# A change to a kernel

A Trainium2 kernel in raw Bass for eight cores. Each change is traced through the code before it is run; then its result is given, and at the end why.

## The inputs

From the reference program:

~~~python
D_MODEL = 1024
BATCH = 4
SEQ = 4096
DEPTH = 1
MIX_WIDTH = D_MODEL
CONV_WIDTH = MIX_WIDTH // 2
CONV_KERNEL = 31
GM_WIDTH = MIX_WIDTH - CONV_WIDTH
GM_HEADS = 8
GM_HEAD_DIM = GM_WIDTH // GM_HEADS
CHUNK = 128
IN_COLS = 2 * CONV_WIDTH + 2 * GM_WIDTH
MEM_LEN = 256
XA_HEADS = 4
XA_HEAD_DIM = D_MODEL // XA_HEADS
FFN_HIDDEN = ((8 * D_MODEL // 3 + 255) // 256) * 256
RMS_EPS = 1e-6
LN_EPS = 1e-5
def setup_inputs(seed: int = 0) -> dict:
    key = jax.random.key(seed)
    ks = jax.random.split(key, 24)
    f32 = jnp.float32
    def nrm(k, shape, scale):
        return jax.random.normal(k, shape, f32) * scale
    def gain(k, n):
        return jnp.ones((n,), f32) + 0.05 * jax.random.normal(k, (n,), f32)
    return {
        "x": nrm(ks[0], (BATCH, SEQ, D_MODEL), 1.0),
        "mem": nrm(ks[1], (BATCH, MEM_LEN, D_MODEL), 1.0),
        "norm_mix_g": gain(ks[2], D_MODEL),
        "w_in": nrm(ks[3], (D_MODEL, IN_COLS), D_MODEL ** -0.5),
        "b_in": nrm(ks[4], (IN_COLS,), 0.02),
        "conv_w": nrm(ks[5], (CONV_KERNEL, CONV_WIDTH), CONV_KERNEL ** -0.5),
        "conv_b": nrm(ks[6], (CONV_WIDTH,), 0.02),
        "conv_ln_g": gain(ks[7], CONV_WIDTH),
        "conv_ln_b": nrm(ks[8], (CONV_WIDTH,), 0.02),
        "gm_ln_g": gain(ks[9], GM_WIDTH),
        "gm_ln_b": nrm(ks[10], (GM_WIDTH,), 0.02),
        "gm_w_s": nrm(ks[11], (GM_HEADS, CHUNK, CHUNK), CHUNK ** -0.5),
        "gm_b_s": jnp.ones((GM_HEADS, CHUNK), f32) + 0.1 * jax.random.normal(ks[12], (GM_HEADS, CHUNK), f32),
        "w_out": nrm(ks[13], (MIX_WIDTH, D_MODEL), MIX_WIDTH ** -0.5),
        "norm_xa_g": gain(ks[14], D_MODEL),
        "mem_norm_g": gain(ks[15], D_MODEL),
        "xa_wq": nrm(ks[16], (D_MODEL, D_MODEL), D_MODEL ** -0.5),
        "xa_wkv": nrm(ks[17], (D_MODEL, 2 * D_MODEL), D_MODEL ** -0.5),
        "xa_wo": nrm(ks[18], (D_MODEL, D_MODEL), D_MODEL ** -0.5),
        "norm_ffn_g": gain(ks[19], D_MODEL),
        "ffn_w_gate_up": nrm(ks[20], (D_MODEL, 2 * FFN_HIDDEN), D_MODEL ** -0.5),
        "ffn_w_down": nrm(ks[21], (FFN_HIDDEN, D_MODEL), FFN_HIDDEN ** -0.5),
        "final_norm_g": gain(ks[22], D_MODEL),
    }
~~~

## The kernel

This version passes the check below. Parts that the changes do not touch are left out, as marked.

~~~python
import numpy as np
import concourse.bass as bass
import concourse.mybir as mybir
from concourse.bass_utils import run_bass_kernel_spmd
F32 = mybir.dt.float32
BF16 = mybir.dt.bfloat16
AF = mybir.ActivationFunctionType
ALU = mybir.AluOpType
NCORES = 8
D = 1024
TOK = 2048
NSUB = TOK // 128
MEM = 256
HID = 2816
FFN_GROUPS = [(0, 6), (6, 6), (12, 5), (17, 5)]
GMAX = 6
NT1 = TOK // 512
KCONV = 31
RMS_EPS = 1e-6
LN_EPS = 1e-5
SCALE = 256 ** -0.5
HEADS = 4
NT2 = TOK // 512
STEPS = [(gi, t) for gi in range(len(FFN_GROUPS)) for t in range(NT2)]
def following(i, r):
    if i + 1 == len(STEPS):
        return None
    if i + 2 == len(STEPS):
        return {1: 0, 2: 1, 4: 2, 5: 3, 6: 4}.get(r)
    return r if r < FFN_GROUPS[STEPS[i + 1][0]][1] else None
class Flag:
    def __init__(self, nc, name, tables):
        self.sem = nc.alloc_semaphore(name)
        self.n = 0
        self.known = tables.get(name, {})
        self.at = {}
        tables[name] = self.at
    def hit(self, *key):
        self.n += 1
        self.at[key] = self.n
        return 1
    def count(self, *key):
        return self.known.get(key, 1)
class Bank:
    def __init__(self, nc, i, half):
        self.half = half
        self.t = half[:, (i % 4) * 512:(i % 4 + 1) * 512]
        self.full = nc.alloc_semaphore("bank%d_full" % i)
        self.out = nc.alloc_semaphore("bank%d_out" % i)
        self.n = 0
    def f32(self, n=512):
        return self.t[:, 0:n]
    def b16(self):
        return self.t.bitcast(BF16)
class Ring:
    def __init__(self, banks):
        self.banks = banks
        self.i = 0
        self.where = {}
    def take(self, *key):
        b = self.banks[self.i % len(self.banks)]
        self.i += 1
        self.where[key] = (b, b.n)
        b.n += 1
        return self.where[key]
    def take4(self, *key):
        self.i = (self.i + 3) // 4 * 4
        return [self.take(*key, j) for j in range(4)]
    def find(self, *key):
        return self.where[key]
class Ctx:
    pass
def rows_landed(eng, k, n):
    eng.wait_ge(k.tr_hs[n % 4], 16 * (n // 4 + 1))
def early3(g):
    return {NSUB - 5: (0,), NSUB - 4: (1, 2), NSUB - 3: (3,)}.get(g, ())
def weights_landed(eng, k, g):
    eng.wait_ge(k.tr_P[g % 2], 16 * (g // 2 + 1))
KB = 1024
def declare(nc, tables):
    k = Ctx()
    def din(name, shape):
        return nc.dram_tensor(name, list(shape), F32, kind="ExternalInput").ap()
    k.x_d = din("x", [TOK, D])
    k.xh_d = din("xh", [32, D])
    k.mem_d = din("mem", [MEM, D])
    k.w_in_d = din("w_in", [D, 2048])
    k.w_out_d = din("w_out", [D, D])
    k.wqT_d = din("wqT", [D, D])
    k.wkv_d = din("xa_wkv", [D, 2 * D])
    k.wo_d = din("xa_wo", [D, D])
    k.wgu_d = din("ffn_w_gate_up", [D, 2 * HID])
    k.wd_d = din("ffn_w_down", [HID, D])
    k.g_mix_d = din("norm_mix_g", [D])
    k.g_xa_d = din("norm_xa_g", [D])
    k.g_ffn_d = din("norm_ffn_g", [D])
    k.g_fin_d = din("final_norm_g", [D])
    k.g_mem_d = din("mem_norm_g", [D])
    k.bv_d = din("bv", [512])
    k.vec_d = din("vec", [128, 40])
    k.tz_d = din("tz", [128, 4, 32, 2, 32])
    k.wst_d = din("wst", [128, 8, 128])
    k.mask_d = din("maskT", [128, 8, 128])
    k.bs_d = din("bs_rep", [128, 4, 128])
    k.ident_d = din("ident", [128, 128])
    k.out_d = nc.dram_tensor("out", [TOK, D], F32, kind="ExternalOutput").ap()
    def load(name):
        return nc.alloc_semaphore("ld_" + name)
    k.ld_ident, k.ld_vec, k.ld_gb1, k.ld_bs, k.ld_bv = (load(n) for n in ("ident", "vec", "gb1", "bs", "bv"))
    k.ld_x = [load("x%d" % g) for g in range(NSUB)]
    k.ld_xh, k.ld_wst, k.ld_mask = load("xh"), load("wst"), load("mask")
    k.ld_win = {n: load("win_" + n) for n in ("a0", "a1", "g0", "g1", "uv")}
    k.ld_tz = [load("tz%d" % i) for i in range(2)]
    k.ld_wout = load("wout")
    k.ld_wk, k.ld_wv, k.ld_wq, k.ld_wo = load("wk"), load("wv"), load("wq"), load("wo")
    k.ld_msb, k.ld_gbm, k.ld_gb2, k.ld_gb3, k.ld_gbf = (load(n) for n in ("msb", "gbm", "gb2", "gb3", "gbf"))
    k.ld_wg = [load("wg%d" % i) for i in range(4)]
    k.ld_wu = [load("wu%d" % i) for i in range(4)]
    k.ld_wd = [load("wd%d" % i) for i in range(4)]
    k.st_out = [nc.alloc_semaphore("st_out%d" % i) for i in range(4)]
    k.st_last = nc.alloc_semaphore("st_last")
    k.tr_hs = [nc.alloc_semaphore("tr_hs%d" % i) for i in range(4)]
    k.tr_P = [nc.alloc_semaphore("tr_P%d" % i) for i in range(2)]
    def flag(name):
        return Flag(nc, name, tables)
    k.ones, k.wsT, k.kc = flag("ones_made"), flag("wsT_made"), flag("kc_made")
    k.zero, k.tbd_p, k.tbd_v = flag("toeplitz_zeroed"), flag("toeplitz_by_pool"), flag("toeplitz_by_dve")
    k.stat, k.lnr, k.rstd = flag("sum_of_squares"), flag("log_mean_square"), flag("rstd_ready")
    k.hs = flag("scaled_rows")
    k.sigh, k.axh = flag("halo_sigmoid"), flag("halo_glu")
    k.aT = flag("glu_transposed")
    k.y, k.ysq = flag("conv_plus_bias"), flag("conv_squared")
    k.gv, k.bn, k.mv = flag("gelu_v"), flag("v_partial_moments"), flag("v_moments")
    k.lnv, k.rsv, k.vh = flag("v_log_variance"), flag("v_rstd"), flag("v_normal")
    k.lmean, k.lln, k.lrstd = flag("ln_mean"), flag("ln_log_variance"), flag("ln_rstd")
    k.sub, k.tt, k.app = flag("ln_centred"), flag("ln_scaled"), flag("ln_applied")
    k.mixg = flag("mix_gm")
    k.mx, k.ex, k.rc, k.pn = flag("row_maximum"), flag("exponentials"), flag("one_over_sum"), flag("attention_rows")
    k.yo = flag("output_rows")
    k.half = flag("half_mean_square")
    halves = [nc.alloc_psum_tensor("ps%s" % n, [128, 2048], F32) for n in "AB"]
    k.banks = [Bank(nc, i, halves[i // 4]) for i in range(8)]
    k.r1 = Ring(k.banks)
    k.r2 = Ring(k.banks)
    k.rs, k.ro, k.rb = Ring(k.banks[0:4]), Ring(k.banks[4:8]), Ring(k.banks[4:8])
    def tile(name, at, shape, dt):
        size = int(np.prod(shape[1:])) * (4 if dt == F32 else 2)
        assert at + size <= 229368 and at % 32 == 0, (name, at)
        return nc.alloc_sbuf_tensor_at("sb_" + name, list(shape), dt, offset=at)
    k.h = tile("h", 16512, [128, NSUB, D], F32)
    p = 16512 + 64 * KB
    k.identb = tile("identb", p, [128, 128], BF16)
    k.ones_b = tile("ones_b", p + 256, [128, 128], BF16)
    k.vec = tile("vec", p + 512, [128, 40], F32)
    k.stat_t = tile("stat", p + 672, [128, 4, NSUB], F32)
    k.lnr_t = tile("lnr", p + 928, [128, 4, NSUB], F32)
    k.rstd_t = tile("rstd", p + 1184, [128, 4, NSUB], F32)
    k.stath = tile("stath", p + 1440, [128, 12], F32)
    k.bn_t = [tile("bn%d" % i, p + 1504 + 96 * i, [128, 4, 6], F32) for i in range(2)]
    k.mv_t = [tile("mv%d" % i, p + 1696 + 32 * i, [128, 4, 2], F32) for i in range(2)]
    k.lnv_t = [tile("lnv%d" % i, p + 1760 + 32 * i, [128, 4], F32) for i in range(2)]
    k.rsv_t = [tile("rsv%d" % i, p + 1824 + 32 * i, [128, 4], F32) for i in range(2)]
    SM = p + 1888
    R0 = SM + 192
    R1, R2, R3, R4, R5 = R0 + 32 * KB, R0 + 48 * KB, R0 + 64 * KB, R0 + 72 * KB, R0 + 104 * KB
    R6 = R5 + 16 * KB + 256
    k.hnT1 = tile("hnT1", R0, [128, 8, TOK], BF16)
    k.w_uv = tile("w_uv", R1, [128, 8, D], BF16)
    k.w_glu = tile("w_glu", R2, [128, 8, D], BF16)
    k.tc = tile("tc", R3, [128, 2, 32, 2, 32], BF16)
    k.tbd = [tile("tbd%d" % i, R4 + 16 * KB * i, [128, 32, 2, 128], BF16) for i in range(2)]
    k.xhalo = tile("xhalo", R4 + 16 * KB, [128, D], F32)
    k.wst_f = tile("wst_f", R4 + 20 * KB, [128, 8, 128], F32)
    k.mask_f = tile("mask_f", R4 + 24 * KB, [128, 8, 128], F32)
    k.hsh = tile("hsh", R4 + 28 * KB, [128, D], BF16)
    k.aTT = tile("aTT", R5, [128, 4, 65, 32], BF16)
    k.yT = tile("yT", R5, [128, 4, 65 * 32], BF16)
    k.junk1 = tile("junk1", R6, [128, D], BF16)
    k.hs1 = [tile("hs1_%d" % i, R6 + 2 * KB + 2 * KB * i, [128, D], BF16) for i in range(2)]
    k.gb1 = tile("gb1", R6 + 6 * KB, [128, D], F32)
    k.sig_t = [tile("sig%d" % i, R6 + 10 * KB + KB * i, [128, 512], BF16) for i in range(2)]
    k.a_t = [tile("a%d" % i, R6 + 12 * KB + KB * i, [128, 512], BF16) for i in range(2)]
    k.hnTh = tile("hnTh", R6 + 14 * KB, [128, 8, 32], BF16)
    k.wsT_t = tile("wsT", R6 + 14 * KB + 512, [128, 8, 128], BF16)
    k.kc_t = tile("kc", R6 + 16 * KB + 512, [128, 4, 128], F32)
    k.bv = tile("bv", R6 + 18 * KB + 512, [128, 512], F32)
    k.sigh_t = tile("sigh", R6 + 20 * KB + 512, [128, 4, 32], BF16)
    k.ah_t = tile("ah", R6 + 20 * KB + 768, [128, 4, 32], BF16)
    k.ytmp = [tile("ytmp%d" % i, R6 + 10 * KB + 2 * KB * i, [128, 512], F32) for i in range(2)]
    k.gz = [tile("gz%d" % i, R6 + 6 * KB + 2 * KB * i, [128, 512], F32) for i in range(2)]
    k.gv_t = tile("gv", R3, [128, 8, 512], BF16)
    k.u_t = tile("u", R6 + 10 * KB, [128, 4, 512], BF16)
    k.tgm = [tile("tgm%d" % i, R6 + 2 * KB + 2 * KB * i, [128, 512], F32) for i in range(2)]
    k.w_out = tile("w_out", R4, [128, 8, D], BF16)
    k.gm_t = tile("gm", R4 + 16 * KB, [128, 4, TOK], BF16)
    k.ysq_t = [tile("ysq%d" % i, R2 + 4 * KB * i, [128, 4, 512], BF16) for i in range(2)]
    k.lnm = [tile("ln_mean%d" % i, R2 + 8 * KB + 2 * KB * i, [128, 512], F32) for i in range(2)]
    k.lns = [tile("ln_rstd%d" % i, R2 + 12 * KB + 2 * KB * i, [128, 512], F32) for i in range(2)]
    k.t1 = [tile("t1_%d" % i, R0 + 16 * KB + 4 * KB * i, [128, 512], F32) for i in range(4)]
    k.wk = tile("wk", R0, [128, 8, D], BF16)
    k.wv = tile("wv", R0 + 16 * KB, [128, 8, D], BF16)
    k.wqT = tile("wqT", R1, [128, 8, D], BF16)
    k.wo = tile("wo", R2, [128, 8, D], BF16)
    k.msb = tile("msb", R3, [128, 2, D], F32)
    k.KT = tile("KT", R4 + 44 * KB, [128, 8, MEM], BF16)
    k.VT = tile("VT", R0 + 68 * KB, [128, 8, MEM], BF16)
    k.A_t = tile("A", R0, [128, 8, D], BF16)
    k.B_t = tile("B", R0 + 16 * KB, [128, 8, D], BF16)
    k.gbm = tile("gbm", R6 + 10 * KB, [128, D], F32)
    k.mnT = tile("mnT", R6 + 10 * KB, [128, 8, MEM], BF16)
    k.hs2 = [tile("hs2_%d" % i, R6 + 10 * KB + 2 * KB * i, [128, D], BF16) for i in range(4)]
    k.junk2 = tile("junk2", R6, [128, D], BF16)
    k.gb2 = tile("gb2", R6 + 2 * KB, [128, D], F32)
    k.hnT2 = [tile("hnT2_%d" % i, R4 + 36 * KB + 2 * KB * i, [128, 8, 128], BF16) for i in range(4)]
    k.PT = [tile("PT%d" % i, R4 + 44 * KB + 2 * KB * i, [128, 8, 128], BF16) for i in range(2)]
    k.P = [tile("P%d" % i, R6 + 6 * KB + 2 * KB * i, [128, HEADS, MEM], BF16) for i in range(2)]
    k.nmax_t = [tile("nmax%d" % i, SM + 32 * i, [128, HEADS], F32) for i in range(2)]
    k.den_t = [tile("den%d" % i, SM + 64 + 32 * i, [128, HEADS], F32) for i in range(2)]
    k.rden_t = [tile("rden%d" % i, SM + 128 + 32 * i, [128, HEADS], F32) for i in range(2)]
    k.wg = [tile("wg0", R4, [128, 8, GMAX * 128], BF16), None]
    k.wu = [tile("wu0", R4 + 12 * KB, [128, 8, GMAX * 128], BF16), None]
    k.wd = [tile("wd0", R4 + 24 * KB, [128, GMAX, D], BF16), None]
    k.hnT3 = tile("hnT3", R0 + 36 * KB, [128, 8, TOK], BF16)
    k.wg[1] = tile("wg1", R0, [128, 8, GMAX * 128], BF16)
    k.wu[1] = tile("wu1", R0 + 12 * KB, [128, 8, GMAX * 128], BF16)
    k.wd[1] = tile("wd1", R0 + 24 * KB, [128, GMAX, D], BF16)
    k.gb3 = tile("gb3", R0 + 68 * KB, [128, D], F32)
    k.gbf = tile("gbf", R6 + 2 * KB, [128, D], F32)
    k.junk3 = k.junk2
    k.hs3 = k.hs2
    k.yb = [tile("yb%d" % j, R4 + 4 * KB * j, [128, D], F32) for j in range(4)]
    k.sgb = [tile("sg%d" % i, R6 + 6 * KB + 2 * KB * i, [128, 512], F32) for i in range(2)]
# ... lines 233 to 235 left out
    def rows(g):
        sp.dma_start(out=k.h[:, g, :], in_=k.x_d[g * 128:(g + 1) * 128, :]).then_inc(k.ld_x[g], 16)
# ... lines 238 to 263 left out
    def rows_transposed2(g):
        sp.wait_ge(k.hs.sem, k.hs.count(1, g))
        if g >= 4:
            for hf in range(2):
                b, n = k.rs.find("S", g - 4, hf)
                sp.wait_ge(b.full, n + 1)
        sp.dma_start_transpose(out=k.hnT2[g % 4][:], in_=k.hs2[(g + 2) % 4][:]).then_inc(k.tr_hs[g % 4], 16)
    def rows_transposed3(g):
        sp.wait_ge(k.hs.sem, k.hs.count(2, g))
        sp.dma_start_transpose(out=k.hnT3[:, :, g * 128:(g + 1) * 128],
                               in_=k.hs3[(g + 2) % 4][:]).then_inc(k.tr_hs[g % 4], 16)
    def weights_transposed(g):
        sp.wait_ge(k.pn.sem, k.pn.count(g))
        if g >= 2:
            for hf in range(2):
                b, n = k.ro.find("O", g - 2, hf)
                sp.wait_ge(b.full, n + 1)
        sp.dma_start_transpose(out=k.PT[g % 2][:],
                               in_=k.P[g % 2][:].rearrange("p h m -> p (h m)")).then_inc(k.tr_P[g % 2], 16)
# ... lines 283 to 311 left out
def load_group(pool, k, gi):
    c0, G = FFN_GROUPS[gi]
    bi = gi % 2
    wgu = k.wgu_d.rearrange("(k p) n -> p k n", p=128)
    pool.dma_start(out=k.wg[bi][:, :, 0:G * 128], in_=wgu[:, :, c0 * 128:(c0 + G) * 128]).then_inc(k.ld_wg[gi], 16)
    pool.dma_start(out=k.wu[bi][:, :, 0:G * 128],
                   in_=wgu[:, :, HID + c0 * 128:HID + (c0 + G) * 128]).then_inc(k.ld_wu[gi], 16)
    pool.dma_start(out=k.wd[bi][:, 0:G, :],
                   in_=k.wd_d[c0 * 128:(c0 + G) * 128, :].rearrange("(g p) n -> p g n", p=128)).then_inc(k.ld_wd[gi], 16)
def expand(eng, k, flag, ch):
    for q in range(4):
        if q > 0:
            eng.wait_ge(flag.sem, flag.count(ch, q - 1))
        i = eng.tensor_copy(out=k.tbd[ch % 2][32 * q:32 * q + 32, :, :, 32 * q:32 * q + 32],
                            in_=k.tc[32 * q:32 * q + 32, ch % 2, :, :, :])
        i.then_inc(flag.sem, flag.hit(ch, q))
def pool_program(pool, k):
    w_in_v = k.w_in_d.rearrange("(k p) n -> p k n", p=128)
# ... lines 330 to 356 left out
    def conv_squares(t):
        pool.wait_ge(k.y.sem, k.y.count(3, t))
        if t >= 2:
            b, n = k.r1.find("Eq", t - 2)
            pool.wait_ge(b.full, n + 1)
        for c in range(4):
            src = k.yT[:, c, 32 + 512 * t:32 + 512 * (t + 1)]
            i = pool.tensor_tensor(out=k.ysq_t[t % 2][:, c, :], in0=src, in1=src, op=ALU.mult)
            i.then_inc(k.ysq.sem, k.ysq.hit(t, c))
    def mixed(t):
        for c in range(4):
            b, n = k.r1.find("mix", t, c)
            pool.wait_ge(b.out, n + 1)
            b, n = k.r1.find("u", t, c)
            pool.wait_ge(b.out, n + 1)
            i = pool.tensor_tensor(out=k.gm_t[:, c, 512 * t:512 * (t + 1)], in0=k.tgm[c % 2][:], in1=k.u_t[:, c, :],
                                   op=ALU.mult)
            i.then_inc(k.mixg.sem, k.mixg.hit(t, c))
    conv_squares(0)
# ... lines 376 to 404 left out
def pe_program(pe, k):
    def group(b, n, out, pairs):
        if n:
            pe.wait_ge(b.out, n)
        m = len(pairs)
        for j, (l, r) in enumerate(pairs):
            i = pe.matmul(out, lhsT=l, rhs=r, start=(j == 0), stop=(j == m - 1))
        i.then_inc(b.full, 1)
    def transposes(ring, key, src):
        b, n = ring.take(*key)
        if n:
            pe.wait_ge(b.out, n)
        pv = b.b16()
        for c in range(len(src)):
            i = pe.transpose(out=pv[:, c * 128:(c + 1) * 128], in_=src[c], identity=k.identb[:])
        i.then_inc(b.full, 1)
    def made(ring, *key):
        b, n = ring.find(*key)
        pe.wait_ge(b.out, n + 1)
    def rows(hs):
        return [hs[:, c * 128:(c + 1) * 128] for c in range(8)]
    def A1(t, s):
        g = 4 * t + s
        pe.wait_ge(k.hs.sem, k.hs.count(0, g))
        transposes(k.r1, ("A1", g), rows(k.hs1[g % 2]))
    def hn1(q, t):
        return k.hnT1[:, q, 512 * t:512 * (t + 1)]
    def glu_gate(t, c):
        pe.wait_ge(k.ld_win["g%d" % (c // 2)], 16)
        b, n = k.r1.take("glu", t, "g", c)
        group(b, n, b.f32(), [(k.w_glu[:, q, 512 + c * 128:512 + (c + 1) * 128], hn1(q, t)) for q in range(8)])
    def glu_value(t, c):
        pe.wait_ge(k.ld_win["a%d" % (c // 2)], 16)
        b, n = k.r1.take("glu", t, "a", c)
        group(b, n, b.f32(), [(k.w_glu[:, q, c * 128:(c + 1) * 128], hn1(q, t)) for q in range(8)])
    def halo():
        made(k.r1, "halo")
        for nm, c0 in (("g", 512), ("a", 0)):
            b, n = k.r1.take("haloglu", nm)
            if n:
                pe.wait_ge(b.out, n)
            for c in range(4):
                for q in range(8):
                    i = pe.matmul(b.t[:, c * 32:(c + 1) * 32], lhsT=k.w_glu[:, q, c0 + c * 128:c0 + (c + 1) * 128],
                                  rhs=k.hnTh[:, q, :], start=(q == 0), stop=(q == 7))
            i.then_inc(b.full, 1)
# ... lines 451 to 511 left out
    def v(t):
        for s in range(4):
            b, n = k.r1.take("v", t, s)
            at = 512 * t + 128 * s
            group(b, n, b.f32(), [(k.hnT1[:, q, at:at + 128], k.w_uv[:, q, 512:1024]) for q in range(8)])
    def u(t):
        for c in range(4):
            b, n = k.r1.take("u", t, c)
            group(b, n, b.f32(), [(k.w_uv[:, q, c * 128:(c + 1) * 128], hn1(q, t)) for q in range(8)])
    def mix(t):
# ... lines 522 to 525 left out
        for s in range(4):
            b, n = four[s]
            pe.wait_ge(k.vh.sem, k.vh.count(t, s))
            for hd in range(8):
                i = pe.matmul(b.t[(hd % 2) * 64:(hd % 2 + 1) * 64, (hd // 2) * 128:(hd // 2 + 1) * 128],
                              lhsT=k.gv_t[:, 4 * (t % 2) + s, hd * 64:(hd + 1) * 64], rhs=k.wsT_t[:, hd, :],
                              start=True, stop=True)
            i.then_inc(b.full, 1)
    def conv_sums(t):
        pe.wait_ge(k.y.sem, k.y.count(3, t))
        b, n = k.r1.take("Es", t)
        group(b, n, b.f32(), [(k.ones_b[:], k.yT[:, c, 32 + 512 * t:32 + 512 * (t + 1)]) for c in range(4)])
        pe.wait_ge(k.ysq.sem, k.ysq.count(t, 3))
        b, n = k.r1.take("Eq", t)
        group(b, n, b.f32(), [(k.ones_b[:], k.ysq_t[t % 2][:, c, :]) for c in range(4)])
    def project(t, s):
        pe.wait_ge(k.app.sem, k.app.count(t, 3))
        pe.wait_ge(k.mixg.sem, k.mixg.count(t, 3))
        pe.wait_ge(k.ld_wout, 16)
        at = 512 * t + 128 * s
        for hf in range(2):
            b, n = k.r1.take("W", t, s, hf)
            group(b, n, b.f32(), [(k.yT[:, q, 32 + at:32 + at + 128] if q < 4 else k.gm_t[:, q - 4, at:at + 128],
                                   k.w_out[:, q, hf * 512:(hf + 1) * 512]) for q in range(8)])
# ... lines 550 to 589 left out
    def memory(nm, w):
        for j in range(4):
            b, n = k.r2.take(nm, j)
            if n:
                pe.wait_ge(b.out, n)
            for dc in (2 * j, 2 * j + 1):
                for q in range(8):
                    i = pe.matmul(b.t[:, (dc % 2) * MEM:(dc % 2 + 1) * MEM], lhsT=w[:, q, dc * 128:(dc + 1) * 128],
                                  rhs=k.mnT[:, q, :], start=(q == 0), stop=(q == 7))
            i.then_inc(b.full, 1)
    def gate_up(i, c):
        gi, t = STEPS[i]
        bi = gi % 2
        for nm, w in (("G", k.wg[bi]), ("U", k.wu[bi])):
            b, n = k.r2.take(nm, i, c)
            group(b, n, b.f32(), [(w[:, q, c * 128:(c + 1) * 128], k.hnT3[:, q, t * 512:(t + 1) * 512])
                                  for q in range(8)])
# ... lines 607 to 623 left out
    def scores(g):
        rows_landed(pe, k, g)
        for hf in range(2):
            b, n = k.rs.take("S", g, hf)
            group(b, n, b.f32(), [(k.hnT2[g % 4][:, q, :], k.A_t[:, q, hf * 512:(hf + 1) * 512]) for q in range(8)])
    def output(g):
        weights_landed(pe, k, g)
        for hf in range(2):
            b, n = k.ro.take("O", g, hf)
            group(b, n, b.f32(), [(k.PT[g % 2][:, j, :], k.B_t[:, j, hf * 512:(hf + 1) * 512]) for j in range(8)])
# ... lines 634 to 665 left out
    for i, (gi, t) in enumerate(STEPS):
        G = FFN_GROUPS[gi][1]
# ... lines 668 to 686 left out
def act_program(act, k):
    def bias(i):
        return k.vec[:, i:i + 1]
    def full(ring, *key):
        b, n = ring.find(*key)
        act.wait_ge(b.full, n + 1)
        return b
    def out(ring, *key):
        b, n = ring.find(*key)
        act.wait_ge(b.out, n + 1)
    def squares(si, g, junk):
        act.wait_ge(k.stat.sem, k.stat.n)
        i = act.activation(out=junk[:], in_=k.h[:, g, :], func=AF.Square, accum_out=k.stat_t[:, si, g:g + 1])
        i.then_inc(k.stat.sem, k.stat.hit(si, g))
    def finish(si, lo, hi):
        act.wait_ge(k.stat.sem, k.stat.count(si, hi - 1))
        i = act.activation(out=k.lnr_t[:, si, lo:hi], in_=k.stat_t[:, si, lo:hi], func=AF.Ln, scale=1.0 / D, bias=RMS_EPS)
        i.then_inc(k.lnr.sem, k.lnr.hit(si, hi))
        act.wait_ge(k.lnr.sem, k.lnr.count(si, hi))
        i = act.activation(out=k.rstd_t[:, si, lo:hi], in_=k.lnr_t[:, si, lo:hi], func=AF.Exp, scale=-0.5)
        i.then_inc(k.rstd.sem, k.rstd.hit(si, hi))
    def finish_h(lo, n, key, np_=128):
        act.wait_ge(k.stat.sem, k.stat.count(key))
        i = act.activation(out=k.stath[0:np_, 4 + lo:4 + lo + n], in_=k.stath[0:np_, lo:lo + n], func=AF.Ln, scale=1.0 / D,
                           bias=RMS_EPS)
        i.then_inc(k.lnr.sem, k.lnr.hit(key))
        act.wait_ge(k.lnr.sem, k.lnr.count(key))
        i = act.activation(out=k.stath[0:np_, 8 + lo:8 + lo + n], in_=k.stath[0:np_, 4 + lo:4 + lo + n], func=AF.Exp, scale=-0.5)
        i.then_inc(k.rstd.sem, k.rstd.hit(key))
    def stats1(t):
        if t == 0:
            half_stats1(0)
            half_stats1(2)
        else:
            for s in range(4):
                act.wait_ge(k.ld_x[4 * t + s], 16)
                squares(0, 4 * t + s, k.junk1)
            finish(0, 4 * t, 4 * t + 4)
    def half_stats1(g):
        for s in range(2):
            act.wait_ge(k.ld_x[g + s], 16)
            squares(0, g + s, k.junk1)
        finish(0, g, g + 2)
    def sigmoid(t, c):
        if c >= 2:
            out(k.r1, "glu", t, "a", c - 2)
        elif t > 0:
            out(k.r1, "glu", t - 1, "a", c + 2)
        b = full(k.r1, "glu", t, "g", c)
        i = act.activation(out=k.sig_t[c % 2][:], in_=b.f32(), func=AF.Sigmoid, bias=bias(4 + c))
        i.then_inc(b.out, 1)
    stats1(0)
    act.wait_ge(k.ld_vec, 16)
    sigmoid(0, 0)
    sigmoid(0, 1)
    half_stats1(4)
    sigmoid(0, 2)
    half_stats1(6)
    sigmoid(0, 3)
    stats1(2)
    act.wait_ge(k.ld_xh, 16)
    act.wait_ge(k.stat.sem, k.stat.n)
    i = act.activation(out=k.junk1[0:32, :], in_=k.xhalo[0:32, :], func=AF.Square, accum_out=k.stath[0:32, 0:1])
    i.then_inc(k.stat.sem, k.stat.hit("halo"))
    finish_h(0, 1, "halo", 32)
    for t in range(1, NT1):
        for c in range(4):
            sigmoid(t, c)
            if t == 2 and c == 0:
                b = full(k.r1, "haloglu", "g")
                for j in range(4):
                    i = act.activation(out=k.sigh_t[:, j, :], in_=b.t[:, j * 32:(j + 1) * 32], func=AF.Sigmoid,
                                       bias=bias(4 + j))
                    if j < 3:
                        i.then_inc(k.sigh.sem, k.sigh.hit(j))
                    else:
                        i.then_inc(b.out, 1)
            if t + 2 < NT1:
                act.wait_ge(k.ld_x[4 * t + 8 + c], 16)
                squares(0, 4 * t + 8 + c, k.junk1)
        if t + 2 < NT1:
            finish(0, 4 * t + 8, 4 * t + 12)
    for ch in range(4):
        for t in range(NT1):
            out(k.r1, "C", ch, t)
            i = act.activation(out=k.yT[:, ch, 32 + 512 * t:32 + 512 * (t + 1)], in_=k.ytmp[(4 * ch + t) % 2][:],
                               func=AF.Identity, bias=bias(16 + ch))
            i.then_inc(k.y.sem, k.y.hit(ch, t))
    def gelu_v(t):
        for s in range(4):
            out(k.r1, "v", t, s)
            if t >= 2:
                full(k.r1, "mix", t - 2, s)
            elif t == 0 and s == 0:
                act.wait_ge(k.tbd_v.sem, k.tbd_v.count(3, 3))
            i = act.activation(out=k.gv_t[:, 4 * (t % 2) + s, :], in_=k.gz[s % 2][:], func=AF.Gelu_apprx_tanh)
            i.then_inc(k.gv.sem, k.gv.hit(t, s))
    def gelu_u(t):
        for c in range(4):
            b = full(k.r1, "u", t, c)
            if t > 0:
                act.wait_ge(k.mixg.sem, k.mixg.count(t - 1, c))
            elif c == 0:
                act.wait_ge(k.y.sem, k.y.count(3, 3))
            i = act.activation(out=k.u_t[:, c, :], in_=b.f32(), func=AF.Gelu_apprx_tanh, bias=bias(8 + c))
            i.then_inc(b.out, 1)
    def rstd_v(t):
        act.wait_ge(k.mv.sem, k.mv.count(t, 3))
        if t >= 2:
            act.wait_ge(k.vh.sem, k.vh.count(t - 2, 3))
        i = act.activation(out=k.lnv_t[t % 2][:], in_=k.mv_t[t % 2][:, :, 1], func=AF.Ln, bias=LN_EPS)
        i.then_inc(k.lnv.sem, k.lnv.hit(t))
        act.wait_ge(k.lnv.sem, k.lnv.count(t))
        i = act.activation(out=k.rsv_t[t % 2][:], in_=k.lnv_t[t % 2][:], func=AF.Exp, scale=-0.5)
        i.then_inc(k.rsv.sem, k.rsv.hit(t))
    def ln_moments(t):
        b = full(k.r1, "Es", t)
        if t >= 2:
            act.wait_ge(k.tt.sem, k.tt.count(t - 2, 3))
        else:
            full(k.r1, "glu", NT1 - 1, "a", 3)
        i = act.activation(out=k.lnm[t % 2][:], in_=b.f32(), func=AF.Copy, scale=1.0 / 512)
        i.then_inc(k.lmean.sem, k.lmean.hit(t))
        i = act.activation(out=k.lns[t % 2][:], in_=b.f32(), func=AF.Square, scale=1.0 / 512)
        i.then_inc(b.out, 1)
    def ln_rstd(t):
        out(k.r1, "Eq", t)
        i = act.activation(out=k.lns[t % 2][:], in_=k.lns[t % 2][:], func=AF.Ln, bias=LN_EPS)
        i.then_inc(k.lln.sem, k.lln.hit(t))
        act.wait_ge(k.lln.sem, k.lln.count(t))
        i = act.activation(out=k.lns[t % 2][:], in_=k.lns[t % 2][:], func=AF.Exp, scale=-0.5)
        i.then_inc(k.lrstd.sem, k.lrstd.hit(t))
    def ln_apply(t):
        for c in range(4):
            act.wait_ge(k.tt.sem, k.tt.count(t, c))
            i = act.activation(out=k.yT[:, c, 32 + 512 * t:32 + 512 * (t + 1)], in_=k.t1[c][:], func=AF.Silu,
                               scale=bias(20 + c), bias=bias(24 + c))
            i.then_inc(k.app.sem, k.app.hit(t, c))
    def squares_mix(t, lo=0, hi=4):
        for s in range(lo, hi):
            out(k.r1, "W", t, s, 0)
            out(k.r1, "W", t, s, 1)
            squares(1, 4 * t + s, k.junk1)
    gelu_v(0)
    rstd_v(0)
    gelu_u(0)
    gelu_v(1)
    rstd_v(1)
    gelu_u(1)
    ln_moments(0)
    gelu_v(2)
    rstd_v(2)
    ln_rstd(0)
    gelu_u(2)
    ln_moments(1)
    gelu_v(3)
    ln_apply(0)
    rstd_v(3)
    ln_rstd(1)
    gelu_u(3)
    ln_apply(1)
    squares_mix(0)
    ln_moments(2)
    ln_rstd(2)
    finish(1, 0, 4)
    ln_apply(2)
    squares_mix(1, 0, 3)
    ln_moments(3)
    squares_mix(1, 3)
    ln_rstd(3)
    finish(1, 4, 8)
    ln_apply(3)
    act.wait_ge(k.ld_msb, 16)
    for mc in range(2):
        act.wait_ge(k.stat.sem, k.stat.n)
        i = act.activation(out=k.junk1[:], in_=k.msb[:, mc, :], func=AF.Square, accum_out=k.stath[:, 2 + mc:3 + mc])
        i.then_inc(k.stat.sem, k.stat.hit("mem" if mc else "mem0"))
    finish_h(2, 2, "mem")
    squares_mix(2)
    finish(1, 8, 12)
    squares_mix(3, 0, 2)
    for mc in range(2):
        b = full(k.r1, "mem", mc)
        i = act.activation(out=k.mnT[:, :, mc * 128:(mc + 1) * 128], in_=b.b16().rearrange("p (c t) -> p c t", c=8),
                           func=AF.Copy)
        i.then_inc(b.out, 1)
    squares_mix(3, 2)
    finish(1, 12, 16)
    for j in range(4):
        b = full(k.r2, "KT", j)
        i = act.activation(out=k.KT[:, 2 * j:2 * j + 2, :], in_=b.f32().rearrange("p (c m) -> p c m", c=2), func=AF.Copy)
        i.then_inc(b.out, 1)
    for q in range(8):
        b = full(k.r2, "A", q, 0)
        act.activation(out=k.A_t[:, q, 0:512], in_=b.f32(), func=AF.Copy, scale=SCALE).then_inc(b.out, 1)
    def exponentials(g):
        for hd in range(HEADS):
            b, n = k.rs.find("S", g, hd // 2)
            act.wait_ge(k.mx.sem, k.mx.count(g, hd // 2))
            if g >= 2 and hd == 0:
                act.wait_ge(k.pn.sem, k.pn.count(g - 2))
                weights_landed(act, k, g - 2)
            i = act.activation(out=k.P[g % 2][:, hd, :], in_=b.t[:, (hd % 2) * MEM:(hd % 2 + 1) * MEM], func=AF.Exp,
                               bias=k.nmax_t[g % 2][:, hd:hd + 1], accum_out=k.den_t[g % 2][:, hd:hd + 1])
            if hd % 2 == 0:
                i.then_inc(k.ex.sem, k.ex.hit(g, hd))
            else:
                i.then_inc(b.out, 1)
    def squares_out(g):
        out(k.ro, "O", g, 0)
        out(k.ro, "O", g, 1)
        squares(2, g, k.junk2)
        if g % 4 == 3:
            finish(2, g - 3, g + 1)
    exponentials(0)
    for j in range(8):
        b = full(k.rb, "B", j, 0)
        act.activation(out=k.B_t[:, j, 0:512], in_=b.f32(), func=AF.Copy).then_inc(b.out, 1)
    exponentials(1)
    for g in range(NSUB):
        if g + 2 < NSUB:
            exponentials(g + 2)
        squares_out(g)
    order = [(i, c) for i in range(len(STEPS)) for c in range(FFN_GROUPS[STEPS[i][0]][1])]
    def gate(i, c):
        m = order.index((i, c))
        b = full(k.r2, "G", i, c)
        if m >= 2:
            out(k.r2, "U", *order[m - 2])
        act.activation(out=k.sgb[m % 2][:], in_=b.f32(), func=AF.Silu).then_inc(b.out, 1)
    def last_stats(g):
        i, s = len(STEPS) - NT2 + g // 4, g % 4
        out(k.r2, "DN", i, s, 0)
        out(k.r2, "DN", i, s, 1)
        squares(3, g, k.junk3)
    def last_row_stats():
        g = NSUB - 1
        out(k.r2, "DN", len(STEPS) - 1, 3, 0)
        act.wait_ge(k.stat.sem, k.stat.n)
        i = act.activation(out=k.junk3[:, 0:512], in_=k.h[:, g, 0:512], func=AF.Square, accum_out=k.stath[:, 0:1])
        i.then_inc(k.stat.sem, k.stat.hit("first_half"))
        act.wait_ge(k.stat.sem, k.stat.count("first_half"))
        i = act.activation(out=k.stath[:, 1:2], in_=k.stath[:, 0:1], func=AF.Copy, scale=1.0 / D, bias=RMS_EPS)
        i.then_inc(k.half.sem, k.half.hit())
        out(k.r2, "DN", len(STEPS) - 1, 3, 1)
        i = act.activation(out=k.junk3[:, 512:1024], in_=k.h[:, g, 512:1024], func=AF.Square,
                           accum_out=k.stat_t[:, 3, g:g + 1])
        i.then_inc(k.stat.sem, k.stat.hit(3, g))
        act.wait_ge(k.half.sem, k.half.count())
        act.wait_ge(k.stat.sem, k.stat.count(3, g))
        i = act.activation(out=k.lnr_t[:, 3, g:g + 1], in_=k.stat_t[:, 3, g:g + 1], func=AF.Ln, scale=1.0 / D,
                           bias=k.stath[:, 1:2])
        i.then_inc(k.lnr.sem, k.lnr.hit(3, g + 1))
        act.wait_ge(k.lnr.sem, k.lnr.count(3, g + 1))
        i = act.activation(out=k.rstd_t[:, 3, g:g + 1], in_=k.lnr_t[:, 3, g:g + 1], func=AF.Exp, scale=-0.5)
        i.then_inc(k.rstd.sem, k.rstd.hit(3, g + 1))
    for c in range(6):
# ... lines 944 to 960 left out
def dve_program(dve, k):
    def bias(i):
        return k.vec[:, i:i + 1]
    def full(ring, *key):
        b, n = ring.find(*key)
        dve.wait_ge(b.full, n + 1)
        return b
    def out(ring, *key):
        b, n = ring.find(*key)
        dve.wait_ge(b.out, n + 1)
    dve.wait_ge(k.ld_gb1, 16)
    def scaled1(g):
        dve.wait_ge(k.rstd.sem, k.rstd.count(0, g // 2 * 2 + 2 if g < 8 else g // 4 * 4 + 4))
        if g >= 2:
            full(k.r1, "A1", g - 2)
        i = dve.scalar_tensor_tensor(out=k.hs1[g % 2][:], in0=k.h[:, g, :], scalar=k.rstd_t[:, 0, g:g + 1],
                                     in1=k.gb1[:], op0=ALU.mult, op1=ALU.mult)
        i.then_inc(k.hs.sem, k.hs.hit(0, g))
    def transposed1(g):
        b = full(k.r1, "A1", g)
        i = dve.tensor_copy(out=k.hnT1[:, :, g * 128:(g + 1) * 128].bitcast(F32),
                            in_=b.f32().rearrange("p (c t) -> p c t", c=8))
        i.then_inc(b.out, 1)
    def glu(t, c):
# ... lines 985 to 988 left out
        elif t > 0:
            dve.wait_ge(k.aT.sem, k.aT.count(t - 1, c + 2))
        i = dve.scalar_tensor_tensor(out=k.a_t[c % 2][:], in0=b.f32(), scalar=bias(c), in1=k.sig_t[c % 2][:],
                                     op0=ALU.add, op1=ALU.mult)
        i.then_inc(b.out, 1)
        out(k.r1, "glu", t, "a", c)
# ... lines 995 to 997 left out
    def halo_rows():
        dve.wait_ge(k.rstd.sem, k.rstd.count("halo"))
        i = dve.scalar_tensor_tensor(out=k.hsh[0:32, :], in0=k.xhalo[0:32, :], scalar=k.stath[0:32, 8:9],
                                     in1=k.gb1[0:32, :], op0=ALU.mult, op1=ALU.mult)
        i.then_inc(k.hs.sem, k.hs.hit("halo"))
    def halo_transposed():
        b = full(k.r1, "halo")
        i = dve.tensor_copy(out=k.hnTh[:].rearrange("p c t -> p (c t)").bitcast(F32), in_=b.f32(128))
        i.then_inc(b.out, 1)
    def halo_glu():
# ... lines 1008 to 1010 left out
        for c in range(4):
            i = dve.scalar_tensor_tensor(out=k.ah_t[:, c, :], in0=b.t[:, c * 32:(c + 1) * 32], scalar=bias(c),
                                         in1=k.sigh_t[:, c, :], op0=ALU.add, op1=ALU.mult)
            if c < 3:
                i.then_inc(k.axh.sem, k.axh.hit(c))
# ... lines 1016 to 1018 left out
        dve.wait_ge(k.axh.sem, k.axh.count(2))
        i = dve.tensor_scalar(out=k.ah_t[:], in0=k.ah_t[:], scalar1=k.vec[:, 36:37], scalar2=None, op0=ALU.mult)
        i.then_inc(k.axh.sem, k.axh.hit("masked"))
        dve.wait_ge(k.axh.sem, k.axh.count("masked"))
# ... lines 1023 to 1045 left out
    for t in range(1, NT1):
        nxt = 4 * t + 4
        more = t + 1 < NT1
        for c in range(4):
# ... lines 1050 to 1055 left out
                transposed1(nxt + 2)
                transposed1(nxt + 3)
            if t == 1 and c == 2:
                halo_rows()
            glu(t, c)
            if c == 0 and more:
                scaled1(nxt + 1)
                transposed1(nxt)
            if c == 1 and more:
                scaled1(nxt + 2)
            if t == 1 and c == 0:
                dve.wait_ge(k.ld_wst, 16)
                dve.wait_ge(k.ld_mask, 16)
                i = dve.tensor_tensor(out=k.wsT_t[:], in0=k.wst_f[:], in1=k.mask_f[:], op=ALU.mult)
                i.then_inc(k.wsT.sem, k.wsT.hit())
            if t == 1 and c == 3:
                halo_transposed()
            if t == 2 and c == 0:
                halo_glu()
            if t == 2 and c == 2:
                dve.wait_ge(k.ld_bs, 16)
                b = full(k.r1, "rowsum")
                for j in range(4):
                    i = dve.scalar_tensor_tensor(out=k.kc_t[:, j, :], in0=b.t[:, j * 128:(j + 1) * 128],
                                                 scalar=bias(32 + j), in1=k.kc_t[:, j, :], op0=ALU.mult, op1=ALU.add)
                    if j < 3:
                        i.then_inc(k.kc.sem, k.kc.hit(j))
                    else:
                        i.then_inc(b.out, 1)
    dve.wait_ge(k.aT.sem, k.aT.count(NT1 - 1, 3))
    for ch in range(4):
        for t in range(NT1):
            if t == 0:
                for j in range(4):
                    b = full(k.r1, "C", ch, j)
            m = 4 * ch + t
            if m >= 2:
                dve.wait_ge(k.y.sem, k.y.count((m - 2) // 4, (m - 2) % 4))
            b, n = k.r1.find("C", ch, t)
            i = dve.transpose(out=k.ytmp[m % 2][:].rearrange("p (b t) -> p b t", t=32),
                              in_=b.half[:].rearrange("p (r b) -> p b r", b=64)[:, 16 * t:16 * t + 16, :])
            i.then_inc(b.out, 1)
        if ch < 2:
            if ch == 0:
                dve.wait_ge(k.ld_tz[1], 16)
            expand(dve, k, k.tbd_v, ch + 2)
    def v_rows(t):
        for s in range(4):
            b = full(k.r1, "v", t, s)
            if s >= 2:
                dve.wait_ge(k.gv.sem, k.gv.count(t, s - 2))
            elif t > 0:
                dve.wait_ge(k.gv.sem, k.gv.count(t - 1, s + 2))
            i = dve.tensor_tensor(out=k.gz[s % 2][:], in0=b.f32(), in1=k.bv[:], op=ALU.add)
            i.then_inc(b.out, 1)
            if s > 0:
                v_moments(t, s - 1)
        v_moments(t, 3)
    def v_moments(t, s):
        dve.wait_ge(k.gv.sem, k.gv.count(t, s))
        if t >= 2 and s == 0:
            dve.wait_ge(k.vh.sem, k.vh.count(t - 2, 3))
            dve.wait_ge(k.mv.sem, k.mv.count(t - 2, 3))
        i = dve.bn_stats(out=k.bn_t[t % 2][:, s, :], in_=k.gv_t[:, 4 * (t % 2) + s, :])
        i.then_inc(k.bn.sem, k.bn.hit(t, s))
        dve.wait_ge(k.bn.sem, k.bn.count(t, s))
        i = dve.bn_aggr(out=k.mv_t[t % 2][:, s, :], in_=k.bn_t[t % 2][:, s, :])
        i.then_inc(k.mv.sem, k.mv.hit(t, s))
    def v_normal(t):
        dve.wait_ge(k.rsv.sem, k.rsv.count(t))
        for s in range(4):
            gv = k.gv_t[:, 4 * (t % 2) + s, :]
            i = dve.tensor_scalar(out=gv, in0=gv, scalar1=k.mv_t[t % 2][:, s, 0:1], scalar2=k.rsv_t[t % 2][:, s:s + 1],
                                  op0=ALU.subtract, op1=ALU.mult)
            i.then_inc(k.vh.sem, k.vh.hit(t, s))
    def mixed(t):
        for j in range(4):
            full(k.r1, "mix", t, j)
        for c in range(4):
            b, n = k.r1.find("mix", t, c)
            if c >= 2:
                dve.wait_ge(k.mixg.sem, k.mixg.count(t, c - 2))
            elif t > 0:
                dve.wait_ge(k.mixg.sem, k.mixg.count(t - 1, c + 2))
            i = dve.scalar_tensor_tensor(out=k.tgm[c % 2][:].rearrange("p (s t) -> p s t", s=4),
                                         in0=b.half[:].rearrange("p (s c t) -> p c s t", s=4, c=4)[:, c],
                                         scalar=bias(28 + c),
                                         in1=k.kc_t[:, c, :].unsqueeze(1).broadcast_to([128, 4, 128]),
                                         op0=ALU.mult, op1=ALU.add)
            i.then_inc(b.out, 1)
    def variance(t):
        b = full(k.r1, "Eq", t)
        out(k.r1, "Es", t)
        i = dve.scalar_tensor_tensor(out=k.lns[t % 2][:], in0=b.f32(), scalar=1.0 / 512, in1=k.lns[t % 2][:],
                                     op0=ALU.mult, op1=ALU.subtract)
        i.then_inc(b.out, 1)
    def ln_scale(t):
        dve.wait_ge(k.lmean.sem, k.lmean.count(t))
        if t == 0:
            full(k.r1, "u", 1, 3)
        for c in range(4):
            if t > 0:
                dve.wait_ge(k.app.sem, k.app.count(t - 1, c))
            i = dve.tensor_tensor(out=k.t1[c][:], in0=k.yT[:, c, 32 + 512 * t:32 + 512 * (t + 1)],
                                  in1=k.lnm[t % 2][:], op=ALU.subtract)
            i.then_inc(k.sub.sem, k.sub.hit(t, c))
            if c == 0:
                dve.wait_ge(k.lrstd.sem, k.lrstd.count(t))
            dve.wait_ge(k.sub.sem, k.sub.count(t, c))
            i = dve.tensor_tensor(out=k.t1[c][:], in0=k.t1[c][:], in1=k.lns[t % 2][:], op=ALU.mult)
            i.then_inc(k.tt.sem, k.tt.hit(t, c))
    def accumulate(ring, key, g, hf):
        b = full(ring, *key)
        i = dve.tensor_tensor(out=k.h[:, g, hf * 512:(hf + 1) * 512], in0=b.f32(), in1=k.h[:, g, hf * 512:(hf + 1) * 512],
                              op=ALU.add)
        i.then_inc(b.out, 1)
    def projected(t):
        for s in range(4):
            for hf in range(2):
                accumulate(k.r1, ("W", t, s, hf), 4 * t + s, hf)
    def scaled2(g):
        dve.wait_ge(k.rstd.sem, k.rstd.count(1, g // 4 * 4 + 4))
        if g >= 4:
            rows_landed(dve, k, g - 4)
        elif g < 2:
            full(k.r1, "mem", g)
        else:
            full(k.r2, "VT", 3)
        i = dve.scalar_tensor_tensor(out=k.hs2[(g + 2) % 4][:], in0=k.h[:, g, :], scalar=k.rstd_t[:, 1, g:g + 1],
                                     in1=k.gb2[:], op0=ALU.mult, op1=ALU.mult)
        i.then_inc(k.hs.sem, k.hs.hit(1, g))
    dve.wait_ge(k.ld_bv, 16)
    v_rows(0)
    v_normal(0)
    v_rows(1)
    mixed(0)
    v_normal(1)
    variance(0)
    v_rows(2)
    mixed(1)
    v_normal(2)
    variance(1)
    v_rows(3)
    ln_scale(0)
    mixed(2)
    v_normal(3)
    ln_scale(1)
    projected(0)
    mixed(3)
    variance(2)
    ln_scale(2)
    projected(1)
    variance(3)
    ln_scale(3)
    projected(2)
    dve.wait_ge(k.ld_gbm, 16)
    dve.wait_ge(k.rstd.sem, k.rstd.count("mem"))
    dve.wait_ge(k.mixg.sem, k.mixg.count(NT1 - 1, 3))
    for mc in range(2):
        i = dve.scalar_tensor_tensor(out=k.hs2[mc + 2][:], in0=k.msb[:, mc, :], scalar=k.stath[:, 10 + mc:11 + mc],
                                     in1=k.gbm[:], op0=ALU.mult, op1=ALU.mult)
        i.then_inc(k.hs.sem, k.hs.hit("mem", mc))
    projected(3)
    dve.wait_ge(k.ld_gb2, 16)
    scaled2(0)
    scaled2(1)
    for q in range(8):
        b = full(k.r2, "A", q, 1)
        i = dve.tensor_scalar(out=k.A_t[:, q, 512:1024], in0=b.f32(), scalar1=SCALE, scalar2=None, op0=ALU.mult)
        i.then_inc(b.out, 1)
    for j in range(4):
        b = full(k.r2, "VT", j)
        i = dve.tensor_copy(out=k.VT[:, 2 * j:2 * j + 2, :], in_=b.f32().rearrange("p (c m) -> p c m", c=2))
        i.then_inc(b.out, 1)
    scaled2(2)
    scaled2(3)
    def maxima(g):
        for hf in range(2):
            b = full(k.rs, "S", g, hf)
            if g >= 2:
                out(k.rs, "S", g - 2, 1)
            i = dve.tensor_reduce(out=k.nmax_t[g % 2][:, 2 * hf:2 * hf + 2], in_=b.f32().rearrange("p (h m) -> p h m", h=2),
                                  axis=mybir.AxisListType.X, op=ALU.max, negate=True)
            i.then_inc(k.mx.sem, k.mx.hit(g, hf))
    def normal(g):
        out(k.rs, "S", g, 0)
        out(k.rs, "S", g, 1)
        dve.wait_ge(k.ex.sem, k.ex.count(g, 2))
        if g >= 2:
            dve.wait_ge(k.pn.sem, k.pn.count(g - 2))
        i = dve.reciprocal(out=k.rden_t[g % 2][:], in_=k.den_t[g % 2][:])
        i.then_inc(k.rc.sem, k.rc.hit(g))
        dve.wait_ge(k.rc.sem, k.rc.count(g))
        for hd in range(HEADS):
            p = k.P[g % 2][:, hd, :]
            i = dve.tensor_scalar(out=p, in0=p, scalar1=k.rden_t[g % 2][:, hd:hd + 1], scalar2=None, op0=ALU.mult)
            i.then_inc(k.pn.sem, k.pn.hit(g) if hd == HEADS - 1 else k.pn.hit(g, hd))
    def scaled3(g):
        dve.wait_ge(k.rstd.sem, k.rstd.count(2, g // 4 * 4 + 4))
        rows_landed(dve, k, 16 + g - 4)
        i = dve.scalar_tensor_tensor(out=k.hs3[(g + 2) % 4][:], in0=k.h[:, g, :], scalar=k.rstd_t[:, 2, g:g + 1],
                                     in1=k.gb3[:], op0=ALU.mult, op1=ALU.mult)
        i.then_inc(k.hs.sem, k.hs.hit(2, g))
    maxima(0)
    maxima(1)
    for j in range(8):
        b = full(k.rb, "B", j, 1)
        dve.tensor_copy(out=k.B_t[:, j, 512:1024], in_=b.f32()).then_inc(b.out, 1)
        if j == 1:
            normal(0)
    dve.wait_ge(k.ld_gb3, 16)
    for g in range(NSUB):
        if g + 1 < NSUB:
            normal(g + 1)
        if g + 4 < NSUB:
# ... lines 1271 to 1278 left out
    def hidden(i, c):
        m = order.index((i, c))
        out(k.r2, "G", i, c)
        b = full(k.r2, "U", i, c)
        dve.tensor_tensor(out=k.hmid[i % 2][:, c, :], in0=b.f32(), in1=k.sgb[m % 2][:], op=ALU.mult).then_inc(b.out, 1)
    def rows_out(g):
        dve.wait_ge(k.rstd.sem, k.rstd.count(3, g + 1 if g >= NSUB - 4 else g // 2 * 2 + 2))
        if g >= 4:
            dve.wait_ge(k.st_out[g % 4], 16 * (g // 4))
        i = dve.scalar_tensor_tensor(out=k.yb[g % 4][:], in0=k.h[:, g, :], scalar=k.rstd_t[:, 3, g:g + 1], in1=k.gbf[:],
                                     op0=ALU.mult, op1=ALU.mult)
        i.then_inc(k.yo.sem, k.yo.hit(g))
    def last_row_out():
        g = NSUB - 1
        dve.wait_ge(k.rstd.sem, k.rstd.count(3, g + 1))
        dve.wait_ge(k.st_out[g % 4], 16 * (g // 4))
        for hf in range(2):
            half = slice(hf * 512, (hf + 1) * 512)
            i = dve.scalar_tensor_tensor(out=k.yb[g % 4][:, half], in0=k.h[:, g, half], scalar=k.rstd_t[:, 3, g:g + 1],
                                         in1=k.gbf[:, half], op0=ALU.mult, op1=ALU.mult)
            i.then_inc(k.yo.sem, k.yo.hit(g, hf))
    for g in range(4, 8):
# ... lines 1301 to 1323 left out
def emit(tables):
    nc = bass.Bass("TRN2", target_bir_lowering=False)
    k = declare(nc, tables)
    pe_program(nc.tensor, k)
    act_program(nc.scalar, k)
    dve_program(nc.vector, k)
    pool_program(nc.gpsimd, k)
    sync_program(nc.sync, k)
    return nc
def build_nc():
    tables = {}
    emit(tables)
    return emit(tables)
def make_in_maps(inputs):
# ... lines 1338 to 1340 left out
    B, SEQ, _ = x.shape
# ... lines 1342 to 1344 left out
    def pp(v):
        return np.ascontiguousarray(v.reshape(-1, 128).T)
# ... lines 1347 to 1371 left out
    for core in range(NCORES):
# ... lines 1373 to 1375 left out
        if t0 == 0:
            xh = np.zeros((32, D), np.float32)
            flag = 0.0
        else:
            xh = x[b, t0 - 32:t0]
            flag = 1.0
        vec = np.zeros((128, 40), np.float32)
        vec[:, :36] = vec_base
        vec[:, 36] = flag
        m = dict(shared)
        m.update(x=np.ascontiguousarray(xs), xh=np.ascontiguousarray(xh), mem=mem[b], vec=vec)
        in_maps.append(m)
    return in_maps, (B, SEQ, per_b)
def kernel(**inputs):
    in_maps, (B, SEQ, per_b) = make_in_maps(inputs)
    nc = build_nc()
    res = run_bass_kernel_spmd(nc, in_maps, core_ids=list(range(NCORES)))
    out = np.empty((B, SEQ, D), np.float32)
    for core in range(NCORES):
        b, part = divmod(core, per_b)
        out[b, part * TOK:(part + 1) * TOK] = res.results[core]["out"]
    return out
~~~

## The check

Each version is built for the chip and then run in the instruction-level simulator with its race detector on. The run must end, and the outputs must be finite and agree with the reference within bounds. A version can fail by a data race, a semaphore race, a deadlock, NaN or inf, wrong values, a read of memory that it has not written, or a refusal by the build. The simulator fills memory that was never written with NaN and refuses most reads of bytes that still belong to an earlier tile.

## Change 1, to the kernel above

~~~diff
--- before.py
+++ after.py
@@ -132,6 +132,7 @@
     k.y, k.ysq = flag("conv_plus_bias"), flag("conv_squared")
     k.gv, k.bn, k.mv = flag("gelu_v"), flag("v_partial_moments"), flag("v_moments")
     k.lnv, k.rsv, k.vh = flag("v_log_variance"), flag("v_rstd"), flag("v_normal")
+    k.nmv = flag("v_shift")
     k.lmean, k.lln, k.lrstd = flag("ln_mean"), flag("ln_log_variance"), flag("ln_rstd")
     k.sub, k.tt, k.app = flag("ln_centred"), flag("ln_scaled"), flag("ln_applied")
     k.mixg = flag("mix_gm")
@@ -160,6 +161,7 @@
     k.mv_t = [tile("mv%d" % i, p + 1696 + 32 * i, [128, 4, 2], F32) for i in range(2)]
     k.lnv_t = [tile("lnv%d" % i, p + 1760 + 32 * i, [128, 4], F32) for i in range(2)]
     k.rsv_t = [tile("rsv%d" % i, p + 1824 + 32 * i, [128, 4], F32) for i in range(2)]
+    k.nmv_t = [tile("nmv%d" % i, p + 1888 + 32 * i, [128, 4], F32) for i in range(2)]
     SM = p + 1888
     R0 = SM + 192
     R1, R2, R3, R4, R5 = R0 + 32 * KB, R0 + 48 * KB, R0 + 64 * KB, R0 + 72 * KB, R0 + 104 * KB
@@ -799,6 +801,12 @@
         act.wait_ge(k.lnv.sem, k.lnv.count(t))
         i = act.activation(out=k.rsv_t[t % 2][:], in_=k.lnv_t[t % 2][:], func=AF.Exp, scale=-0.5)
         i.then_inc(k.rsv.sem, k.rsv.hit(t))
+        act.wait_ge(k.nmv.sem, k.nmv.count(t))
+        for s in range(4):
+            gv = k.gv_t[:, 4 * (t % 2) + s, :]
+            i = act.activation(out=gv, in_=gv, func=AF.Identity, scale=k.rsv_t[t % 2][:, s:s + 1],
+                               bias=k.nmv_t[t % 2][:, s:s + 1])
+            i.then_inc(k.vh.sem, k.vh.hit(t, s))
     def ln_moments(t):
         b = full(k.r1, "Es", t)
         if t >= 2:
@@ -840,8 +848,8 @@
     gelu_u(2)
     ln_moments(1)
     gelu_v(3)
+    rstd_v(3)
     ln_apply(0)
-    rstd_v(3)
     ln_rstd(1)
     gelu_u(3)
     ln_apply(1)
@@ -1122,12 +1130,11 @@
         i = dve.bn_aggr(out=k.mv_t[t % 2][:, s, :], in_=k.bn_t[t % 2][:, s, :])
         i.then_inc(k.mv.sem, k.mv.hit(t, s))
     def v_normal(t):
+        dve.wait_ge(k.mv.sem, k.mv.count(t, 3))
         dve.wait_ge(k.rsv.sem, k.rsv.count(t))
-        for s in range(4):
-            gv = k.gv_t[:, 4 * (t % 2) + s, :]
-            i = dve.tensor_scalar(out=gv, in0=gv, scalar1=k.mv_t[t % 2][:, s, 0:1], scalar2=k.rsv_t[t % 2][:, s:s + 1],
-                                  op0=ALU.subtract, op1=ALU.mult)
-            i.then_inc(k.vh.sem, k.vh.hit(t, s))
+        i = dve.scalar_tensor_tensor(out=k.nmv_t[t % 2][:], in0=k.mv_t[t % 2][:, :, 0], scalar=-1.0, in1=k.rsv_t[t % 2][:],
+                                     op0=ALU.mult, op1=ALU.mult)
+        i.then_inc(k.nmv.sem, k.nmv.hit(t))
     def mixed(t):
         for j in range(4):
             full(k.r1, "mix", t, j)
@@ -1188,17 +1195,17 @@
     v_rows(0)
     v_normal(0)
     v_rows(1)
+    v_normal(1)
     mixed(0)
-    v_normal(1)
     variance(0)
     v_rows(2)
+    v_normal(2)
     mixed(1)
-    v_normal(2)
     variance(1)
     v_rows(3)
+    v_normal(3)
     ln_scale(0)
     mixed(2)
-    v_normal(3)
     ln_scale(1)
     projected(0)
     mixed(3)
~~~

### Trace

1. Hunks in order.
 - New flag `k.nmv` ("v_shift").
 - New `nmv_t` pair, [128,4] F32, at `p + 1888 + 32 * i`.
 - ACT's `rstd_v` gains a wait on `nmv` and four in-place Identity activations on `gv_t`, which hit `vh`.
 - ACT's `rstd_v(3)` moves before `ln_apply(0)`.
 - DVE's `v_normal` loses its four `tensor_scalar`; it gains a wait on `mv(t,3)` and one `scalar_tensor_tensor` writing `nmv_t`.
 - DVE's `v_normal(1..3)` calls move earlier.

2. Space: does `nmv_t` share bytes with anything? `p` = 16512+65536 = 82048, so the pair starts at 83936 and 83968, both multiples of 32, 16 bytes each. `SM = p + 1888` is unchanged, and `nmax_t` is at `SM + 32 * i`: the same bytes exactly. First write of `nmax_t` is DVE's `maxima(0)`. Before that, DVE ran `mixed(3)`, whose `full(k.r1, "mix", t, j)` follows PE's wait on `vh(3,s)`, hit by the last ACT readers of `nmv_t`. ACT reads `nmax_t` only after `mx`. The lifetimes are ordered and each name is written before it is read. `rsv_t[1]` ends at p+1872, below the new tile.

3. Operands. `in0=k.mv_t[...][:, :, 0]` is [128,4] with step 2, `in1` is [128,4], the scalar is an immediate; all are F32 in SBUF starting at partition 0. The activation takes [128,1] scale and bias, a form already used with Silu in `ln_apply`; the Trainium skill's page "ScalarE: Activation LUTs" allows per-partition pointers for both. Value: gv*rstd + (-mean*rstd) equals (gv-mean)*rstd. Sign and result agree.

4. Does DVE read finished inputs? `mv(t,3)` is waited, and the same semaphore's earlier increments cover s=0..2; `rsv(t)` is waited as well. For t=0, `bn_aggr` hits mv 1..4, and the wait is for 4. The page on VectorE warns that its drain does not make same-engine read-after-write safe, so the added wait matters, and it is present.

5. Does ACT read finished inputs? `rsv_t` was written by ACT itself just before. `act.wait_ge(k.nmv.sem, k.nmv.count(t))` follows DVE's wait on `rsv(t)`, so the Exp has completed. `gv_t`: gelu hit `gv(t,s)`, DVE waited for it before `bn_stats`, waited `bn(t,s)` before `bn_aggr`, and ACT waited `mv(t,3)`. So gelu has written and `bn_stats` has read before Identity overwrites in place.

6. Reuse at t=2, slot 0. `rstd_v(2)` waits `vh(0,3)` (value 4) before writing `lnv_t` and `rsv_t`; that also covers ACT's Identity(0) and, through `nmv(0)`, DVE's product. `v_moments(2,0)` waits `vh(0,3)` before rewriting `bn_t` and `mv_t`. DVE's write of `nmv_t[0]` waits `rsv(2)`, after that `vh` wait on ACT. `gelu_v(2)` waits `full(mix,0,s)`, which follows PE's read and `vh(0,s)`. t=3 repeats this on slot 1. No unordered reuse.

7. `vh` changes its producer. Printed hits now come from ACT only, values 1..16 in order; PE waits `vh.count(t, s)`, with numbers from the first emission. `nmv` counts 1..4, all from DVE. One incrementing engine each: no ambiguous wait.

8. Can the new handshake cycle? t=0: ACT `rsv(0)` → DVE `v_normal(0)` → `nmv(0)` → ACT. DVE has nothing between `v_rows(0)` and it. t=1: `v_normal(1)` now precedes `mixed(0)`. Everything on ACT before `rstd_v(1)`, `gelu_u(0)` included, was already needed by `v_rows(1)`, since `v_moments(1,3)` waits `gv(1,3)`. `rstd_v(1)` itself then needs only `mv(1,3)`. t=2: `gv(2,3)` likewise covers `gelu_u(1)` and `ln_moments(0)`; `rstd_v(2)` adds `vh(0,3)`, already hit by ACT. So delaying `mixed(1)` creates no new need.

9. t=3: had `ln_apply(0)` stayed ahead of `rstd_v(3)`, DVE's `v_normal(3)` before `ln_scale(0)` would wait for `rsv(3)` behind `tt(0)`, a cycle. The swap puts `rstd_v(3)` first, needing `mv(3,3)` and `vh(1,3)`. DVE then runs `ln_scale(0)`, ACT `ln_apply(0)`, and `ln_scale(1)` gets `app(0,c)` and `lrstd(1)`. The cycle is closed by that hunk.

10. PE's call order and the head of `mix` are left out. `vh(t,s)` depends on nothing beyond `v_rows(t)` and `rstd_v(t)`, as formerly, and `mixed(t-1)` already followed `v_rows(t)`; the unseen order gains no edge closing a loop. The `rsv` wait stays. The removed `tensor_scalar` block took no other wait with it.

11. Weighing: no fault found. The riskiest new access is Identity's in-place write of `gv_t` with its `nmv_t` bias; `act.wait_ge(k.nmv.sem, k.nmv.count(t))` closes it, with the `mv(t,3)` wait. The forecast is that the version should pass; the remaining doubt is PE's unseen order.

Verdict before the run: it passes the check (chance of passing: 90 in 100).

### Result

The version passed the check. It also gave the right result on a Trainium2 chip.

## Why change 1 passed

A near version deadlocked:

~~~text
DeadlockException: Deadlock detected!
simulate(): machine quiescent with 5 timeline(s) still parked — deadlock:
  Core 0: ACT waits for DVE, DVE waits for ACT.
  Core 0: ACT is stuck at I-5605 (EventSemaphore, just before kernel.py:830): ln_scaled (Sem190) is 0 and must be >= 1. DVE I-6839 (TensorTensor, kernel.py:1172) would add 1, but comes 7 instructions after I-6832, where DVE is stuck; 15 more instructions would add to it.
  Core 0: DVE is stuck at I-6832 (EventSemaphore, just before kernel.py:1135): v_rstd (Sem183) is 3 and must be >= 4. ACT I-5617 (Activation, kernel.py:802) would add 1, but comes 12 instructions after I-5605, where ACT is stuck.
[cut]
~~~

From that version to this one:

~~~diff
--- before.py
+++ after.py
@@ -849,6 +849,6 @@
     ln_moments(1)
     gelu_v(3)
+    rstd_v(3)
     ln_apply(0)
-    rstd_v(3)
     ln_rstd(1)
     gelu_u(3)
~~~

The place most easily broken is the ACT order around `gelu_v(3)`. The change puts `v_normal(3)` ahead of `ln_scale(0)` on DVE, so DVE's `dve.wait_ge(k.rsv.sem, k.rsv.count(t))` for t=3 must be met before any `tt` hit. ACT's `ln_apply(0)` needs exactly those hits. The line that keeps it right is `rstd_v(3)`, now called directly before `ln_apply(0)`.

The near version differs only there, and its message names both ends. ACT is held at I-5605 because `ln_scaled` is 0; its supplier, I-6839, stands 7 instructions behind DVE's stop. DVE is held at I-6832 because `v_rstd` is 3 of 4; its supplier, I-5617, stands 12 instructions behind ACT's stop. The printed bodies of `ln_apply`, `rstd_v`, `v_normal` and `ln_scale` give the same 12 and 7.

In the kernel before the change ACT also ran `ln_apply(0)` first, but there `v_normal(3)` followed `ln_scale(0)` and `mixed(2)`, so no cycle existed. The deciding rule, that an unmet wait holds every later instruction of its engine, is shown by the message. The data hazards are closed by the waits on `mv`, `rsv`, `nmv` and `vh`, together with older waits such as those on `gv` and `full(mix,t-2,s)`. The chip gave the right result as well.

The trace in hindsight. Step 9 decided it: it gave the near version's cycle, through `rsv(3)` and `tt(0)`, and the hunk that removes it. It lists `mv(3,3)` and `vh(1,3)` but leaves out `nmv(3)`, which `v_normal(3)` supplies before `ln_scale(0)`. Step 8's "needs only `mv(1,3)`" leaves out `nmv(1)` in the same way.

Step 4 overstates "so the added wait matters". ACT signals `rsv(t)` only after its own wait on `mv(t,3)`, so DVE's wait on `rsv(t)` already orders the read of `mv_t`. The kernel before the change read `mv_t` there behind the `rsv` wait alone and passed.

Step 10 is false in "nothing beyond `v_rows(t)` and `rstd_v(t)`, as formerly". Formerly `vh(3,s)` came from DVE's `v_normal(3)`, queued behind `ln_scale(0)` and `mixed(2)`; now it needs `nmv(3)` as well. The new placement drops those older dependencies, so the verdict stands.

Step 10 also rested on PE's unprinted call order and the head of `mix`; the passing run settles that doubt for the simulator, and the chip gave the right result.

To carry over. When a change moves work between two engines and moves a call earlier on one, walk both queues for each pair of waits that cross between them, and check that at least one of the two suppliers stands ahead of its own engine's wait on the other.
